# A change to a kernel

A Trainium2 kernel in raw Bass. Each change is traced through the code before it is run; then its result is given, and at the end why.

## The inputs

From the reference program:

~~~python
D_MODEL = 1024
BATCH = 1
SEQ = 1024
DEPTH = 1
HEAD_DIM = 64
ATTN_GROUPS = ((128, 1), (512, 4), (2048, 16))
HEADS_PER_GROUP = 4
N_ATTN_HEADS = HEADS_PER_GROUP * len(ATTN_GROUPS)
ATTN_WIDTH = N_ATTN_HEADS * HEAD_DIM
ATTN_OUT_WIDTH = HEADS_PER_GROUP * HEAD_DIM
LRU_WIDTH = D_MODEL
LRU_BLOCKS = 16
LRU_BLOCK_WIDTH = LRU_WIDTH // LRU_BLOCKS
LRU_C = 8.0
CONV_WIDTH = 4
N_EXPERTS = 16
CAPACITY_FACTOR = 2
EXPERT_FF = 2 * D_MODEL
ROPE_THETA = 10000.0
NORM_EPS = 1e-6
NEG_INF = -1e30
IN_WIDTH = 3 * ATTN_WIDTH + 2 * LRU_WIDTH + 2 * D_MODEL
IN_SPLITS = (ATTN_WIDTH, 2 * ATTN_WIDTH, 3 * ATTN_WIDTH, 3 * ATTN_WIDTH + LRU_WIDTH,
             3 * ATTN_WIDTH + 2 * LRU_WIDTH, 3 * ATTN_WIDTH + 2 * LRU_WIDTH + D_MODEL)
kernel_name = 'hybrid_dilated_attn_rglru_ec_moe_block'
~~~

The reference program's inputs, by name, type and shape:

~~~text
x: float32 [1, 1024, 1024]
c: float32 [1, 1024]
positions: int32 [1, 1024]
w_ada: float32 [1, 1024, 6144]
b_ada: float32 [1, 6144]
norm1_w: float32 [1, 1024]
w_in: float32 [1, 1024, 6400]
q_norm_w: float32 [1, 12, 64]
k_norm_w: float32 [1, 12, 64]
conv_w: float32 [1, 4, 1, 1024]
conv_b: float32 [1, 1024]
lru_w_a: float32 [1, 2, 16, 64, 64]
lru_b_a: float32 [1, 2, 1024]
lru_w_x: float32 [1, 2, 16, 64, 64]
lru_b_x: float32 [1, 2, 1024]
lru_lambda: float32 [1, 2, 1024]
w_attn_branch: float32 [1, 256, 1024]
w_lru_branch: float32 [1, 1024, 1024]
w_out: float32 [1, 1024, 1024]
norm2_w: float32 [1, 1024]
w_router: float32 [1, 1024, 16]
w_gate: float32 [1, 16, 1024, 2048]
w_up: float32 [1, 16, 1024, 2048]
w_down: float32 [1, 16, 2048, 1024]
~~~

## The kernel

This version passes the check below. Parts that the changes do not touch are left out, as marked.

~~~python
from contextlib import ExitStack
import numpy as np
import concourse.bass as bass
from concourse import mybir
P = 128
F32 = mybir.dt.float32
F32R = mybir.dt.float32r
I32 = mybir.dt.int32
U32 = mybir.dt.uint32
ALU = mybir.AluOpType
ACT = mybir.ActivationFunctionType
AX = mybir.AxisListType
D = 1024
T = 1024
KC = D // P
TT = T // P
HALF = 512
HD = 64
GROUPS = 3
ROWS = 32
# ... lines 21 to 29 left out
RAW = 3
# ... lines 31 to 40 left out
C_ONE = C_ID + P
C_EPS = C_ONE + 1
# ... lines 43 to 54 left out
C_GROUP = C_ROW0 + TT
C_SLOT = C_GROUP + E
# ... lines 57 to 108 left out
class Build:
# ... lines 110 to 114 left out
        self.items = {}
        counts = {"ada": 0, "split": 0, "pe": 0}
        self.freed_by = []
        for kind, n, reader in self.plan:
# ... lines 119 to 134 left out
        self.split_ready = self.sem("split_ready")
        self.pair_done = self.sem("pair_done")
# ... lines 137 to 141 left out
        self.hi = self.sb("hi_ring", [P, 2, D], F32R, ctx)
        self.lo = self.sb("lo_ring", [P, 2, D], F32R, ctx)
# ... lines 144 to 147 left out
    def sem(self, name):
        return self.ctx.enter_context(self.nc.semaphore(name))
# ... lines 150 to 162 left out
        if kind in ("v", "ga", "gl"):
# ... lines 164 to 172 left out
        if kind in ("lru", "vv"):
# ... lines 174 to 177 left out
    def fetch_count(self, sp, total):
        while self.issued < total:
            u = self.issued
            k, m, _ = self.plan[u]
            if u >= RAW:
                group, count = self.freed_by[u - RAW]
# ... lines 184 to 208 left out
        if kind in ("lru", "vv"):
# ... lines 210 to 213 left out
    def shaped(self, ring, kind, slot):
        if kind == "v":
            return ring[:, slot, :].rearrange("p (c n) -> p c n", c=4)
        if kind in ("lru", "vv"):
            return ring[:, slot, :].rearrange("p (c n) -> p c n", c=2)
        if kind == "out":
            return ring[:, slot, :]
        return ring[:, slot, :].rearrange("p (c n) -> p c n", c=KC)
    def split_high(self, act, kind, n, i):
        k = self.items[(kind, n)] + i
        if (kind, n) == ("vv", 2):
            n = 0
        self.arrived(act, kind, n)
        if k >= 2:
            act.wait_ge(self.pair_done, k - 1)
        self.nc.scalar.activation(self.shaped(self.hi, kind, k % 2), self.item(kind, n, i),
                                  ACT.Copy).then_inc(self.hi_ready, 1)
    def split_low(self, dve, kind, n, i):
        k = self.items[(kind, n)] + i
        if (kind, n) == ("vv", 2):
            n = 0
        dve.wait_ge(self.hi_ready, k + 1)
        self.nc.vector.tensor_tensor(self.shaped(self.lo, kind, k % 2), self.item(kind, n, i),
                                     self.shaped(self.hi, kind, k % 2).bitcast(F32),
                                     ALU.subtract).then_inc(self.split_ready, 1)
    def project(self, out2, kind, n, i, moving_hi, moving_lo, halves=(0, 1)):
        k = self.items[(kind, n)] + i
        self.nc.tensor.wait_ge(self.split_ready, k + 1)
        whi, wlo = (self.shaped(r, kind, k % 2) for r in (self.hi, self.lo))
        for half in halves:
            cols = slice(half * HALF, (half + 1) * HALF)
            for c in range(KC):
                for w, a in ((whi, moving_hi), (whi, moving_lo), (wlo, moving_hi)):
                    last = self.nc.tensor.matmul(out2[:, cols], w[:, c, :], a[:, c, cols],
                                                 start=(c == 0 and w is whi and a is moving_hi),
                                                 stop=(c == KC - 1 and w is wlo))
        if 1 in halves:
            last.then_inc(self.pair_done, 1)
        return last
FIRST_COLS, LATER_COLS = slice(0, P), slice(P, T)
class Chain:
    def __init__(self, eng, sem, n=0):
        self.eng, self.sem, self.n = eng, sem, n
# ... lines 257 to 263 left out
def out_low(b, dve, g, n, parts=(0, 1)):
    dve.wait_ge(b.out_hi, n + 1)
    if len(parts) == 2:
        b.nc.vector.tensor_tensor(g.h_lo[:, 2 * n:2 * n + 2, :], b.unit("out", n),
                                  g.h_hi[:, 2 * n:2 * n + 2, :].bitcast(F32), ALU.subtract).then_inc(b.out_read, 1)
# ... lines 269 to 292 left out
        at = 2 * ada_columns(u) + i
        last = b.nc.tensor.matmul(ps_mod[:, at:at + 1], acc[:, u % 2, i * P:(i + 1) * P],
                                  ones_col, start=True, stop=True)
    last.then_inc(acc_free, 1)
def stage_front(b, g):
# ... lines 298 to 303 left out
    with ExitStack() as ctx:
# ... lines 305 to 307 left out
        std_ready, inverted, rstd_hi, rstd_lo = b.sem("qk_std"), b.sem("qk_rstd"), b.sem("rstd_hi"), b.sem("rstd_lo")
        spread_ps, normalised = b.sem("spread_ps"), b.sem("qk_normalised")
        v_ps, v_read, link, mod_ready = b.sem("v_ps"), b.sem("v_read"), b.sem("dve_link"), b.sem("mod_ready")
# ... lines 311 to 317 left out
        h_hi, h_lo, pool_link = b.sem("h_hi"), b.sem("h_lo"), b.sem("pool_link")
# ... lines 319 to 324 left out
        rstd = rot[0:ROWS, :]
        r_split = b.sb("rstd_split", [P, T], F32R, ctx)
        head_rows = b.sb("head_rows", [P, n_heads, HD], F32R, ctx)
        spare = g.v[:, 0:6 * T].rearrange("p (s n) -> p s n", n=T)
        sin, cos, square, turns, raw_qk = (spare[:, 0, :], spare[:, 1, :], spare[:, 2, :], spare[:, 3, :],
                                           spare[:, 4:6, :])
        angle, swapped = rot, turns
# ... lines 332 to 337 stand in the diff
        ps_s = b.ps("ps_headsums", [P, 2, HALF], ctx)
        ps_r = b.ps("ps_spread", [P, HALF], ctx)
        ps_mod = b.ps("ps_mod1", [P, HALF], ctx)
        const, par_a, par_b, mod, cact, acc = g.const, g.par_a, g.par_b, g.mod, g.cact, g.acc
        ps_ada, ps_par = ps_s, ps_r
# ... lines 343 to 353 left out
        halves = [slice(0, HALF), slice(HALF, T)]
# ... lines 355 to 372 left out
        def _(act):
# ... lines 374 to 388 left out
            for t in range(TT):
# ... lines 390 to 394 left out
                nc.scalar.activation(std[:, t:t + 1], ss[:, t:t + 1], ACT.Sqrt, scale=1.0 / D,
                                     bias=const[:, C_EPS:C_EPS + 1]).then_inc(x_std, 1)
            for i in range(2):
                b.split_high(act, "qk", 0, i)
            for t in range(TT // 2, TT):
# ... lines 400 to 402 left out
                for dst, c in ((xt_six[:, 4:6, tile], 0), (xt_two[:, :, tile], 2)):
                    nc.scalar.activation(dst, bank[:, c:c + 2, :], ACT.Copy).then_inc(xt_read_act, 1)
            act.wait_ge(xt_read, dve_reads(TT - 1))
            act.wait_ge(xt_read_act, act_reads(TT - 1))
            for c in range(KC):
                if c == KC - 2:
                    act.wait_ge(folded, 256)
                    act.wait_ge(h_lo, 2)
                    nc.scalar.activation(sin[:, :], angle[:, :], ACT.Sin, scale=const[:, C_SIGN:C_SIGN + 1]).then_inc(trig, 1)
                    nc.scalar.activation(cos[:, :], angle[:, :], ACT.Abs).then_inc(trig, 1)
                    act.wait_ge(trig, 2)
                    nc.scalar.activation(cos[:, :], cos[:, :], ACT.Sin, scale=-1.0,
                                         bias=const[:, C_PI2:C_PI2 + 1]).then_inc(trig, 1)
                act.wait_ge(mod1_ready, c // 2 + 1)
                nc.scalar.activation(g.h_hi[:, c, :], x_t(c), ACT.Identity, scale=mod[:, 8 + c:9 + c],
                                     bias=mod[:, c:c + 1]).then_inc(h_hi, 1)
            b.split_high(act, "qk", 1, 0)
            for j in range(n_qk):
                act.wait_ge(b.pair_done, item(j) + 1)
# ... lines 422 to 426 left out
                nc.scalar.activation(square[:, :], proj_out(j), ACT.Square).then_inc(sq_ready, 1)
                nc.scalar.activation(raw_qk[:, j % 2, :], proj_out(j), ACT.Identity,
                                     scale=par_a[:, w:w + 1]).then_inc(sq_ready, 1)
                if j == 0:
                    for at in (0, ROWS):
                        nc.scalar.activation(head_rows[at:at + ROWS, :, :],
                                             const[at:at + ROWS, C_ID + at:C_ID + at + n_heads].unsqueeze(2).to_broadcast(
                                                 [ROWS, n_heads, HD]), ACT.Copy).then_inc(rstd_hi, 1)
                    nc.scalar.activation(head_rows[2 * ROWS:P, :, :],
                                         const[2 * ROWS:P, C_ID:C_ID + n_heads].unsqueeze(2).to_broadcast(
                                             [P - 2 * ROWS, n_heads, HD]), ACT.Copy).then_inc(rstd_hi, 1)
                    nc.scalar.activation(r_split[2 * ROWS:P, :],
                                         const[2 * ROWS:P, C_ID:C_ID + 1].to_broadcast([P - 2 * ROWS, T]),
                                         ACT.Copy).then_inc(rstd_hi, 1)
# ... lines 441 to 450 left out
            def v0_out(t):
                act.wait_ge(v_ps, t + 1)
                nc.scalar.activation(g.v0[:, t, :], ps_a[:, t % 4, 0:UNIT], ACT.Copy).then_inc(v_read, 1)
            act.wait_ge(rot_read, n_qk)
            for t in range(3):
# ... lines 456 to 470 stand in the diff
                b.split_high(act, "vv", 1, i)
            for t in range(4):
                act.wait_ge(v_ps, V0_TILES + t + 1)
# ... lines 474 to 479 stand in the diff
        @block.gpsimd
        def _(pool):
# ... lines 482 to 498 left out
            for n in range(4):
                for r in range(4):
                    pool.dma_start(angle[ROWS * r:ROWS * (r + 1), n * quarter:(n + 1) * quarter],
                                   compact[ROWS * n:ROWS * (n + 1), :]).then_inc(folded, 16)
        @block.vector
        def _(dve):
# ... lines 505 to 538 left out
            def modulate(c):
                dve.wait_ge(h_hi, c + 1)
                chain(nc.vector.tensor_scalar(x_t(c), x_t(c), mod[:, 8 + c:9 + c], mod[:, c:c + 1], ALU.mult, ALU.add))
                nc.vector.tensor_tensor(g.h_lo[:, c, :], x_t(c), g.h_hi[:, c, :].bitcast(F32), ALU.subtract).then_inc(h_lo, 1)
# ... lines 543 to 562 left out
            for j in range(n_qk):
# ... lines 564 to 569 left out
                if 0 < j < n_qk - 2:
                    b.split_low(dve, "qk", (j + 2) // 2, j % 2)
                elif j:
# ... lines 573 to 580 stand in the diff
            ada_unit(b, dve, chain, 20, acc, g.acc_free, cact)
            def normalise(m):
                j, h = divmod(m, 2)
                dve.wait_ge(spread_ps, m + 1)
                qk, by = place(j)[:, halves[h]], spread[m % 3]
# ... lines 586 to 592 left out
            for k, (r, m, t) in enumerate(vv_steps):
                if V0_TILES - lag + k < n_spread:
                    normalise(V0_TILES - lag + k)
                if (r, m, t) in ((0, 0, 3), (0, 1, 3)):
                    b.split_low(dve, "vv", 1, m)
                if (r, m, t) in ((1, 2, 3), (1, 3, 3)):
# ... lines 599 to 604 stand in the diff
            nc.vector.scalar_tensor_tensor(out=mod[:, 32:40], in0=mod[:, 32:40], scalar=1.0,
                                           in1=par_a[:, A_N2:A_N2 + 8], op0=ALU.add,
                                           op1=ALU.mult).then_inc(mod_ready, 1)
        @block.tensor
        def _(pe):
# ... lines 610 to 617 stand in the diff
                b.arrived(pe, "ada", u)
                if u >= 2:
# ... lines 620 to 656 left out
            def first_two(c):
                pe.wait_ge(h_lo, c + 1)
                for i in range(2):
                    k = item(i)
                    pe.wait_ge(b.split_ready, k + 1)
                    whi, wlo = (b.shaped(r, "qk", k % 2) for r in (b.hi, b.lo))
# ... lines 663 to 666 left out
                    if c == KC - 1:
                        last.then_inc(b.pair_done, 1)
# ... lines 669 to 707 left out
            for part in range(2):
                pe.wait_ge(b.split_ready, k + part + 1)
# ... lines 710 to 713 left out
            for t in range(V0_TILES):
# ... lines 715 to 718 left out
                if t == V0_TILES - 2:
# ... lines 720 to 722 left out
                    first_part.then_inc(b.pair_done, 1)
# ... lines 724 to 726 left out
                if t == V0_TILES - 1:
                    v0_part(t, 1)
                    pe.wait_ge(v_ps, V0_TILES)
                    pe.sem_inc(b.pair_done, 1)
# ... lines 731 to 735 left out
            for k, (r, m, t) in enumerate(vv_steps):
                if t == 0:
                    pe.wait_ge(b.split_ready, vv_item(m) + 1)
                first, final = m == (0, 2)[r], m == vv_last[r]
# ... lines 740 to 751 left out
                if final:
                    last.then_inc(v_ps, 1)
                    if t == 3 and r == 1:
                        pe.wait_ge(v_ps, V0_TILES + 4 * r + 4)
                        pe.sem_inc(b.pair_done, 1)
                elif t == 3 and (r, m) not in ((0, 2), (0, 3)):
                    last.then_inc(b.pair_done, 1)
# ... lines 759 to 761 left out
                    ada_sum(b, pe, {1: 21, 3: 22, 5: 23}[m], acc, g.acc_free, ps_mod, const[:, C_ONE:C_ONE + 1])
def stage_attention(b, g):
# ... lines 764 to 770 stand in the diff
        t_ps, t_read_act, t_read_dve = b.sem("t_ps"), b.sem("t_read_act"), b.sem("t_read_dve")
# ... lines 772 to 777 stand in the diff
        prob_t = [own_t[:, 0, :], own_t[:, 1, :], spare_t[:, 0, :], spare_t[:, 1, :]]
        own0 = b.sb("own0", [P, 2, 2, 2, TT], ctx=ctx)
# ... lines 780 to 783 left out
        ps_s, ps_e = g.ps_proj[:, 0:3, :], g.ps_proj[:, 3, :]
        ps_x, ps_y = (g.ps_proj[:, n:n + 2, :].rearrange("p a n -> p (a n)") for n in (0, 2))
# ... lines 786 to 791 stand in the diff
        row12, row0 = const[:, C_ROW12:C_ROW0], const[:, C_ROW0:C_GROUP]
        spread_bank = lambda h, n: (ps_t, ps_o)[n // 2][:, n % 2, :] if h else ps_e
        block = ctx.enter_context(nc.Block())
        def window(m):
            first, end = max(0, P * m - HD), min(T, P * m + P + HD)
# ... lines 797 to 802 left out
        def _(pe):
            def scores(k):
                h, m = steps[k]
                tile, keys1 = slice(m * P, (m + 1) * P), slice(m // 2 * WINDOW, (m // 2 + 1) * WINDOW)
                at, end, first, last_key = window(m)
# ... lines 808 to 813 left out
                score(0, 2, ps_s[:, 2, 0:P], tile).then_inc(s_ps, 1)
# ... lines 815 to 817 left out
                score(0, 1, ps_s[:, 0, WINDOW:HALF], keys1).then_inc(s_ps, 1)
                pe.wait_ge(s_ps, 3 * k + 1)
                score(1, 2, ps_s[:, 2, P:2 * P], tile).then_inc(s_ps, 1)
            def transpose(u):
# ... lines 822 to 828 left out
                for n in range(2, 5):
                    last = nc.tensor.transpose(flat_t[:, n * P:(n + 1) * P], prob[:, u % SCORED, n * P:(n + 1) * P], ident)
                last.then_inc(t_ps, 1)
            def values(k):
                h, m = steps[k]
# ... lines 834 to 854 stand in the diff
                nc.tensor.matmul(ps_e[:, WINDOW:WINDOW + P], to12, wide[:, 0, 0:P], start=True, stop=True).then_inc(made, 1)
            def join_spread(h, n):
                pe.wait_ge(fed, 3 * h + 3)
                if h:
# ... lines 859 to 864 stand in the diff
                for i in range(4):
                    for s in range(2):
                        at = s * TT + 4 * (n % 2) + i
                        last = nc.tensor.matmul(spread_bank(h, n)[HD * s:HD * (s + 1), i * P:(i + 1) * P],
                                                by[:, at:at + 1].to_broadcast([P, HD]), ident, start=True, stop=True)
                last.then_inc(made, 1)
            parts = [lambda: join_out(0), lambda: None, lambda: join_back(0)] + [lambda n=n: join_spread(0, n) for n in range(4)]
# ... lines 872 to 877 stand in the diff
                        values(k - 2)
                    transpose(2 * k - 1)
                if 0 <= k - JOIN_AT - 1 < len(parts):
# ... lines 881 to 894 stand in the diff
                h, m = steps[u // 2]
                at, end, _, _ = window(m)
                p = prob[:, u % SCORED, :]
                act.wait_ge(max0, u + 1)
                nc.scalar.activation(p[:, at:end], p[:, at:end], ACT.Exp, scale=-1.0, bias=own0[:, h, 0, u % 2, m:m + 1],
                                     accum_out=own0[:, h, 1, u % 2, m:m + 1])
                act.wait_ge(max12, u + 1)
                nc.scalar.activation(p[:, WINDOW:KEYS], p[:, WINDOW:KEYS], ACT.Exp, scale=-1.0,
                                     bias=own12[:, h, 0, u % 2, m:m + 1],
                                     accum_out=own12[:, h, 1, u % 2, m:m + 1]).then_inc(p_ready, 1)
            def evacuate(u):
                act.wait_ge(t_ps, u + 1)
# ... lines 907 to 912 stand in the diff
            for u in range(n_units):
                softmax(u)
# ... lines 915 to 926 stand in the diff
            def maximum(u):
                h, m = steps[u // 2]
                at, end, _, _ = window(m)
                p, s = prob[:, u % SCORED, :], u % 2
                dve.wait_ge(s_ps, 3 * (u // 2) + 3)
                if u >= SCORED:
                    dve.wait_ge(t_ps, u - SCORED + 1)
# ... lines 934 to 944 left out
                dve.sem_inc(s_read, 1)
# ... lines 946 to 949 left out
                nc.vector.tensor_copy(prob_t[u % 4][:, HALF:KEYS], flat_t[:, HALF:KEYS]).then_inc(t_read_dve, 1)
            def keep(k):
# ... lines 952 to 958 stand in the diff
            two = lambda ap: ap.rearrange("p (q r) -> p q r", q=2)
            def join_out(h):
# ... lines 961 to 964 left out
                dve.sem_inc(fed, 1)
            def join_gap(h):
# ... lines 967 to 977 left out
                dve.sem_inc(gap_ready, 1)
            def join_back(h):
# ... lines 980 to 992 left out
                dve.sem_inc(fed, 1)
            def join_scale(h):
# ... lines 995 to 1002 left out
                dve.sem_inc(fed, 1)
            def join_mix(h, n):
                dve.wait_ge(made, 6 * h + 3 + n)
                dve.wait_ge(o_read, TT * (h + 1))
                cols = slice(n % 2 * HALF, (n % 2 + 1) * HALF)
                if n < 2:
                    nc.vector.tensor_tensor(g.attn_t[:, h, cols], out0(h)[:, cols], spread_bank(h, n), ALU.mult).then_inc(mixed, 1)
                    return
                part = out12(h)[:, cols]
                nc.vector.tensor_tensor(part, part, spread_bank(h, n), ALU.mult).then_inc(mixed, 1)
# ... lines 1013 to 1016 left out
            for k in range(len(steps) + 1):
# ... lines 1018 to 1023 left out
                if k:
                    evacuate(2 * k - 1)
# ... lines 1026 to 1032 stand in the diff
                    parts[k - JOIN_AT - 1]()
            keep(len(steps) - 1)
            join_out(1)
# ... lines 1036 to 1043 stand in the diff
    dve.wait_ge(b.pair_done, b.items[("xy", j)] + 1)
    y = g.area[:, (8 + j % 2) * T:(9 + j % 2) * T]
    w = lambda tap: g.par_b[:, B_CW + KC * tap + j:B_CW + KC * tap + j + 1]
    link(b.nc.vector.tensor_scalar(y, x, w(2), g.par_b[:, B_CB + j:B_CB + j + 1], ALU.mult, ALU.add))
    for tap, dst, src in ((0, y[:, 2:T], x[:, 0:T - 2]), (1, y[:, 1:T], x[:, 0:T - 1]), (3, y[:, 0:T - 1], x[:, 1:T])):
        ins = b.nc.vector.scalar_tensor_tensor(out=dst, in0=src, scalar=w(tap), in1=dst, op0=ALU.mult, op1=ALU.add)
        if tap < 3:
            link(ins)
    ins.then_inc(g.conv_done, 1)
def stage_lru(b, g):
# ... lines 1054 to 1060 stand in the diff
        link_act = b.sem("lru_link_act")
        wg = lambda j: g.acc[:, j % 2, :].rearrange("p (w n) -> p w n", n=P)
        recur, inp, decay, root, xc = (g.area[:, 2 * n * T:2 * (n + 1) * T].rearrange("p (a n) -> p a n", a=2)
# ... lines 1064 to 1068 left out
        c4, c2n, half_bias = b.sb("c4", [P, 16], ctx=ctx), b.sb("c2n", [P, 16], ctx=ctx), b.sb("hb", [P, 32], ctx=ctx)
        ps_x, ps_y = g.ps_proj[:, 0:2, :], g.ps_proj[:, 2:4, :]
        ps_ga, ps_gx = b.ps("ps_gate_a", [P, 2, HALF], ctx), b.ps("ps_gate_x", [P, 2, HALF], ctx)
        flat = lambda t: t[:, :, :].rearrange("p a n -> p (a n)")
# ... lines 1073 to 1075 left out
        F, B = 0, 1
# ... lines 1077 to 1099 left out
        @block.scalar
        def _(act):
# ... lines 1102 to 1108 stand in the diff
                nc.scalar.activation(recur[:, way, :], flat(ps_ga), ACT.Tanh, scale=0.5,
                                     bias=half_bias[:, k:k + 1]).then_inc(sem[tanh], 1)
                if j:
                    act.wait_ge(sem[last_read], j)
                nc.scalar.activation(inp[:, way, :], flat(ps_gx), ACT.Tanh, scale=0.5,
                                     bias=half_bias[:, 16 + k:17 + k]).then_inc(sem[tanh], 1)
# ... lines 1115 to 1127 stand in the diff
                    b.split_high(act, "xy", j + 2, i)
                elif j + 2 == KC:
                    b.split_high(act, "ga", 0, i)
                elif i == 0:
                    b.split_high(act, "gl", 0, 0)
            for j in range(KC):
# ... lines 1134 to 1137 left out
                if j + 1 == KC:
                    act.wait_ge(sem["lru_done"], KC - 1)
                    act.wait_ge(b.pair_done, b.items[("ga", 0)] + 1)
                    nc.scalar.activation(g.gate(0), flat(ps_x), ACT.Tanh, scale=0.5).then_inc(g.gate_tanh, 1)
                for way in (F, B):
                    nc.scalar.activation(root[:, way, :], root[:, way, :], ACT.Sqrt).then_inc(sem["sqrt"], 1)
# ... lines 1144 to 1146 left out
            act.wait_ge(b.pair_done, b.items[("ga", 0)] + 2)
            nc.scalar.activation(g.third_gate, flat(ps_y), ACT.Tanh, scale=0.5).then_inc(g.gate_tanh, 1)
        @block.vector
        def _(dve):
            link = g.dve_chain = Chain(dve, g.dve_chain.sem, g.dve_chain.n)
            def conv_of(j):
                if j >= 2:
                    dve.wait_ge(sem["lru_done"], j - 1)
                conv(b, g, dve, link, j, flat(ps_x))
            def before_root(j, way, tanh):
# ... lines 1157 to 1171 stand in the diff
            link(nc.vector.reciprocal(s, s))
            link(nc.vector.tensor_tensor(s, e, s, ALU.mult))
            link(nc.vector.tensor_tensor(s2, s, s, ALU.mult))
            link(nc.vector.tensor_scalar(q, s2, 1.0 / 17, None, ALU.mult))
            for n in (15, 13, 11, 9, 7, 5, 3):
                link(nc.vector.scalar_tensor_tensor(out=q, in0=q, scalar=1.0 / n, in1=s2, op0=ALU.add, op1=ALU.mult))
            link(nc.vector.scalar_tensor_tensor(out=q, in0=q, scalar=1.0, in1=s, op0=ALU.add, op1=ALU.mult))
            link(nc.vector.tensor_scalar(q, q, 2.0, None, ALU.mult))
            link(nc.vector.tensor_scalar(s, par[:, B_LAM:B_LAM + 16], -1.0, 0.0, ALU.mult, ALU.max))
            link(nc.vector.tensor_tensor(q, q, s, ALU.add))
            link(nc.vector.tensor_scalar(c4[:, :], q, -4.0, None, ALU.mult))
# ... lines 1183 to 1189 stand in the diff
                elif j + 2 == KC:
                    b.split_low(dve, "ga", 0, i)
                elif i == 0:
                    b.split_low(dve, "gl", 0, 0)
            for j in range(KC):
                if j + 1 < KC:
                    conv_of(j + 1)
                next_item(j, 0)
# ... lines 1198 to 1209 stand in the diff
                    b.split_low(dve, "gl", 0, 1)
                dve.wait_ge(sem["scan_f"], j + 1)
                link(nc.vector.tensor_tensor(h, h, inp[:, B, :], ALU.add))
                dve.wait_ge(sem["gelu_done"], j + 1)
                nc.vector.tensor_tensor(g.lru_t[:, j, :], g.lru_t[:, j, :], h, ALU.mult).then_inc(sem["lru_done"], 1)
        @block.tensor
        def _(pe):
# ... lines 1217 to 1225 left out
            def second_gate(chunks):
                k = b.items[("ga", 0)] + 1
                pe.wait_ge(b.split_ready, k + 1)
                whi, wlo = (b.shaped(ring, "ga", k % 2) for ring in (b.hi, b.lo))
                for c in chunks:
                    for h in range(2):
                        cols = slice(h * HALF, (h + 1) * HALF)
                        for m, (w, a) in enumerate(((whi, g.h_hi), (whi, g.h_lo), (wlo, g.h_hi))):
                            last = nc.tensor.matmul(ps_y[:, h, :], w[:, c, :], a[:, c, cols],
                                                    start=(c == 0 and m == 0), stop=(c == KC - 1 and m == 2))
                    if c == KC - 1:
                        last.then_inc(b.pair_done, 1)
# ... lines 1238 to 1251 stand in the diff
                pe.wait_ge(sem["tanh_f"], 2 * j + 2)
                gates(j, B, "gates_b")
# ... lines 1254 to 1258 left out
def merge_parts(b, g, ctx):
# ... lines 1260 to 1275 left out
    flat = lambda t: t[:, :, :].rearrange("p a n -> p (a n)")
# ... lines 1277 to 1286 left out
    def piece_free(eng, k):
        if k >= 2 and k % 2 == 0:
            eng.wait_ge(piece_done, k // 2)
        elif k >= 2:
            eng.wait_ge(b.pair_done, lru_item(k - 2) + 1)
    def leave(eng, step, banks, copy):
        o, h = steps[step]
        for n in banks:
            if n < 3:
                eng.wait_ge(step_ps, 3 * step + n + 1)
            else:
                eng.wait_ge(b.pair_done, lru_item(KC * step + KC - 1) + 1)
            copy(g.merged[:, 4 * o + n, h * HALF:(h + 1) * HALF], ps_b[:, n, :])
    def merge_sync(sp):
        b.fetch_count(sp, len(b.plan))
    def merge_scalar(act):
        copy = lambda dst, src: nc.scalar.activation(dst, src, ACT.Copy).then_inc(left_act, 1)
        def tanh(p):
            act.wait_ge(b.pair_done, item(p) + 1)
            if p >= 4:
                act.wait_ge(merged_done, 2 * (p // 4) - 1 + p % 2)
            for cols in (FIRST_COLS, LATER_COLS) if p == n_gates - 1 else (slice(0, T),):
                nc.scalar.activation(gate(p)[:, cols], gate_out(p)[:, cols], ACT.Tanh, scale=0.5).then_inc(gate_tanh, 1)
        for k in range(n_pieces):
# ... lines 1311 to 1315 left out
            nc.scalar.activation(piece_hi[:, k % 2, :], piece(k), ACT.Copy).then_inc(piece_hi_ready, 1)
# ... lines 1317 to 1379 left out
        def add(c, cols=slice(0, T), part=0):
# ... lines 1381 to 1434 left out
    def merge_tensor(pe):
        b.project(gate_out(3), *gate_of(3), g.h_hi, g.h_lo, halves=(1,))
        for k in range(n_pieces):
# ... lines 1438 to 1441 left out
            whi, wlo = (b.shaped(r, "lru", lru_item(k) % 2)[:, c % 2, :] for r in (b.hi, b.lo))
# ... lines 1443 to 1481 left out
        whi, wlo = (b.shaped(r, "gl", k % 2) for r in (b.hi, b.lo))
# ... lines 1483 to 1497 left out
def out_parts(b, g, ctx, out, h2_dram):
# ... lines 1499 to 1504 left out
    sem = {n: b.sem("out_" + n) for n in names}
# ... lines 1506 to 1513 left out
    part, group_sum = b.sb("router_part", [P, P], ctx=ctx), g.const[:, C_GROUP:C_SLOT]
# ... lines 1515 to 1521 left out
    const, mod = g.const, g.mod
# ... lines 1523 to 1569 left out
    def out_scalar(act):
        def row(r):
            act.wait_ge(sem["rows_ps"], ROW_ORDER.index(r) + 1)
            for h, bank in enumerate(row_banks(r)):
                nc.scalar.activation(rows(r)[:, h * HALF:(h + 1) * HALF], bank, ACT.Copy,
                                     scale=0.5 if r == 0 else 1.0).then_inc(sem["rows_ready"], 1)
# ... lines 1576 to 1602 left out
        def square(t, h):
            act.wait_ge(sem["x1_ready"], 2 * t + h + 1)
            nc.scalar.activation(squares[:, col_half(h)], x1[:, t % 2, col_half(h)], ACT.Square,
                                 accum_out=stat[:, t % 2, 3 * h:3 * h + 1]).then_inc(sem["square"], 1)
        for t in range(TT):
# ... lines 1608 to 1612 left out
            act.wait_ge(sem["square"], 2 * t + 2)
            act.wait_ge(sem["mean_of"], t + 1)
            nc.scalar.activation(stat[:, t % 2, 1:2], stat[:, t % 2, 3:4], ACT.Sqrt, scale=1.0 / D,
                                 bias=stat[:, t % 2, 4:5]).then_inc(sem["std"], 1)
# ... lines 1617 to 1641 left out
        pool.dma_start(token, d["const"][:, C_TOKEN:C_ALL]).then_inc(sem["token_in"], 16)
# ... lines 1643 to 1655 left out
        chain = g.dve_chain = Chain(dve, g.dve_chain.sem, g.dve_chain.n)
# ... lines 1657 to 1689 left out
                    dve.wait_ge(sem["square"], 2 * t + 1)
# ... lines 1691 to 1725 left out
        chain(nc.vector.scalar_tensor_tensor(out=picked_out, in0=ranks, scalar=slot, in1=token, op0=ALU.is_equal,
                                             op1=ALU.mult, accum_out=token_f[:, :]))
# ... lines 1728 to 1843 left out
TURNS = {2: 0, 4: 1, 7: 2, 8: "x", 9: 3}
# ... lines 1845 to 1857 left out
    kind, q = TILES[t]
# ... lines 1859 to 1865 left out
def stage_experts(b, g, out, h2_dram, before):
    nc, d = b.nc, b.dram
    with ExitStack() as ctx:
# ... lines 1869 to 1876 left out
        h_hi, h_lo = b.sb("moe_h_hi", [P, 4, 4, P], F32R, ctx), b.sb("moe_h_lo", [P, 4, 4, P], F32R, ctx)
# ... lines 1878 to 1900 left out
        at = {name: t for t, name in enumerate(TILES)}
# ... lines 1902 to 1933 left out
        def _(act):
# ... lines 1935 to 1940 left out
            def turn(count, what):
                src, hi, _ = turn_view(what)
# ... lines 1943 to 1957 left out
            def expert(e, first=False, last=False):
                turns = FIRST_TURNS if first else TURNS
                for t, (kind, q) in enumerate(TILES):
                    if first and t == CHOICE_AFTER:
                        sorted_lists()
                    if t in turns and not (last and turns[t] == "x"):
                        count = turns_before(e, turns[t], first) + 1
# ... lines 1965 to 2211 left out
        g.const = b.sb("const", [P, C_END])
# ... lines 2213 to 2220 left out
        g.area = flat_tiles[:, ring_end:]
        g.h_hi, g.h_lo = b.sb("h_hi", [P, KC, T], F32R), b.sb("h_lo", [P, KC, T], F32R)
# ... lines 2223 to 2232 left out
            g.attn_t = b.sb("attn_t", [P, 2, T], ctx=mixer)
# ... lines 2234 to 2247 left out
            g.lru_t = b.sb("lru_t", [P, KC, T], ctx=mixer)
# ... lines 2249 to 2269 left out
~~~

## The check

Each version is built for the chip and then run in the instruction-level simulator with its race detector on. The run must end, and the outputs must be finite and agree with the reference within bounds. A version can fail by a data race, a semaphore race, a deadlock, NaN or inf, wrong values, a read of memory that it has not written, or a refusal by the build. The simulator fills memory that was never written with NaN and refuses most reads of bytes that still belong to an earlier tile. The race detector takes semaphore waits and drains, with what follows from them, as order. Queue order serves between TensorE's matmuls and transposes, except in the row-tile case below; on another engine it does not order a compute instruction's write after an earlier compute instruction's read, whatever the distance. It also counts as data races, when nothing orders them, two engines on one PSUM bank and 32-partition quadrant, reads included; two matmuls from different row tiles of one tiling mode into one bank and quadrant; and two Pool instructions in which different Q7 cores both read or both write the same 16 partitions, the cores being counted from each operand's start partition. A wait on an engine's compute instruction covers its earlier compute instructions. Most reads of SBUF or PSUM bytes last written under another tensor's name are refused, padding included.

## Change 1, to the kernel above

~~~diff
--- before.py
+++ after.py
@@ -332,6 +332,7 @@
         quarter = T // 4
         pos, less, whole, compact = (g.attn_t[:, 0, n * quarter:(n + 1) * quarter] for n in range(4))
         pos = pos.bitcast(I32)
+        head_std = g.attn_t[:, 1, 0:quarter]
         xt_six, xt_two = spare[:, 0:6, :], g.k_rest[:, 0:2, :]
         x_t = lambda c: xt_six[:, c, :] if c < 6 else xt_two[:, c - 6, :]
         ps_a = b.ps("ps_proj", [P, 4, HALF], ctx)
@@ -456,15 +457,14 @@
                 v0_out(t)
             act.wait_ge(rotated, n_qk)
             act.wait_ge(sum_done, n_qk)
-            for h in range(2):
-                nc.scalar.activation(rstd[:, halves[h]], ps_s[ROWS * h:ROWS * (h + 1), h, :], ACT.Sqrt,
-                                     bias=const[0:ROWS, C_EPS:C_EPS + 1]).then_inc(std_ready, 1)
+            nc.scalar.activation(head_std, ps_s[:, 0, 0:quarter], ACT.Sqrt,
+                                 bias=const[:, C_EPS:C_EPS + 1]).then_inc(std_ready, 1)
             for t in range(3, V0_TILES):
                 if t == V0_TILES - 2:
                     b.split_high(act, "vv", 0, 0)
                 v0_out(t)
                 if t == lag - 4:
-                    act.wait_ge(inverted, 1)
+                    act.wait_ge(inverted, 4)
                     nc.scalar.activation(r_split[0:ROWS, :], rstd[:, :], ACT.Copy).then_inc(rstd_hi, 1)
             b.split_high(act, "vv", 0, 1)
             for i in range(2):
@@ -474,6 +474,7 @@
                 nc.scalar.activation(g.v12[:, t, :], ps_a[:, t, :], ACT.Copy).then_inc(v_read, 1)
             for i in range(2):
                 b.split_high(act, "vv", 2, i)
+            b.split_high(act, "xy", 0, 0)
             for t in range(4):
                 act.wait_ge(v_ps, V0_TILES + 4 + t + 1)
                 nc.scalar.activation(g.v12[:, 4 + t, :], ps_a[:, t, :], ACT.Copy).then_inc(v_read, 1)
@@ -573,8 +574,11 @@
                     b.split_low(dve, "v", 0, j % 2)
                 ada_unit(b, dve, chain, 8 + j, acc, g.acc_free, cact)
             rotate(n_qk - 1)
-            dve.wait_ge(std_ready, 2)
-            nc.vector.reciprocal(rstd[:, :], rstd[:, :]).then_inc(inverted, 1)
+            dve.wait_ge(std_ready, 1)
+            for n in range(4):
+                nc.vector.reciprocal(rstd[:, n * quarter:(n + 1) * quarter],
+                                     head_std[ROWS * n:ROWS * (n + 1), :]).then_inc(inverted, 1)
+            dve.wait_ge(inverted, 4)
             dve.wait_ge(rstd_hi, 5)
             nc.vector.tensor_tensor(r_split[ROWS:2 * ROWS, :], rstd[:, :], r_split[0:ROWS, :].bitcast(F32), ALU.subtract).then_inc(rstd_lo, 1)
             dve.wait_ge(rotated, n_qk)
@@ -599,6 +603,7 @@
                     b.split_low(dve, "vv", 2, m - 2)
                 if (r, m, t) in ((0, 0, 1), (0, 2, 1), (1, 4, 1)):
                     ada_unit(b, dve, chain, {0: 21, 2: 22, 4: 23}[m], acc, g.acc_free, cact)
+            b.split_low(dve, "xy", 0, 0)
             dve.wait_ge(g.acc_free, 24)
             chain(nc.vector.tensor_tensor(mod[:, 16:48], ps_mod[:, 16:48], par_a[:, A_BADA + 16:A_BADA + 48],
                                           ALU.add))
@@ -610,8 +615,9 @@
             def head_sums(j):
                 pe.wait_ge(sq_ready, 2 * j + 1)
                 at = C_SEL + ROWS - 2 - 2 * j
-                for h in range(2):
-                    last = nc.tensor.matmul(ps_s[ROWS * h:ROWS * (h + 1), h, :], const[:, at:at + ROWS], square[:, halves[h]],
+                for n in range(4):
+                    last = nc.tensor.matmul(ps_s[ROWS * n:ROWS * (n + 1), 0, 0:quarter], const[:, at:at + ROWS],
+                                            square[:, n * quarter:(n + 1) * quarter],
                                             start=(j == 0), stop=(j == n_qk - 1))
                 last.then_inc(sum_done, 1)
             def ada_rows(u):
@@ -764,7 +770,11 @@
     nc = b.nc
     steps = [(h, m) for h in range(2) for m in range(TT)]
     n_units = 2 * len(steps)
-    SCORED, JOIN_AT, SPLIT_AT = 3, TT, (5, 11)
+    SCORED, JOIN_AT = 3, TT
+    SPLIT_AT = {5: (0, 1), 19: (1, 0)}
+    FILL = [10, 8, 5, 5, 5, 5, 5, 5, 6, 6, 6, 6, 0, 8, 8, 8]
+    HALF_FILL = 3 * KC
+    LEAVE_AT = {14: 0, 15: 1, 23: 2}
     with ExitStack() as ctx:
         s_ps, s_read = b.sem("s_ps"), b.sem("s_read")
         max0, max12, p_ready = b.sem("max0_ready"), b.sem("max12_ready"), b.sem("p_ready")
@@ -772,6 +782,7 @@
         pv_done, o_read = b.sem("pv_done"), b.sem("o_read")
         fed, made, gap_ready, gap_exp = b.sem("join_fed"), b.sem("join_made"), b.sem("join_gap"), b.sem("join_exp")
         mixed = b.sem("join_mixed")
+        fill_done, fill_out = b.sem("fill_done"), b.sem("fill_out")
         prob = b.sb("prob", [P, SCORED, KEYS], ctx=ctx)
         own_t = b.sb("prob_t", [P, 2, KEYS], ctx=ctx)
         spare_t = b.raw[:, b.order[("xy", 2)] % RAW, 0:2 * KEYS].rearrange("p (s n) -> p s n", s=2)
@@ -786,6 +797,9 @@
         ps_t = b.ps("ps_t", [P, 2, HALF], ctx)
         ps_o = b.ps("ps_o", [P, 2, HALF], ctx)
         const = g.const
+        values_out = ps_o[:, 0, 0:2 * P]
+        fill_bank = lambda part: ps_e if part == 1 else ps_o[:, 1, :]
+        fill_place = lambda part: g.area[:, (6, 4)[part // 2] * T + part % 2 * HALF:(6, 4)[part // 2] * T + (part % 2 + 1) * HALF]
         flat_t = ps_t[:, :, :].rearrange("p a n -> p (a n)")
         ident = const[:, C_ID:C_ID + P]
         to0, to12 = const[:, C_TO0:C_TO12], const[:, C_TO12:C_ROW12]
@@ -834,21 +848,41 @@
                 heads = [slice((2 * h + s) * HD, (2 * h + s + 1) * HD) for s in range(2)]
                 pe.wait_ge(t_read_act, 2 * k + 2)
                 pe.wait_ge(t_read_dve, 2 * k + 2)
-                if k >= 2:
-                    pe.wait_ge(o_read, k - 1)
+                if k:
+                    pe.wait_ge(o_read, k)
                 tiles = [(g.v0[:, m + n, :], rows) for n, (_, *rows) in enumerate(blocks0(m))]
                 tiles += [(v, (0, P)) for v in (g.v12[:, 2 * (m // 2), :], g.v12[:, 2 * (m // 2) + 1, :], g.v12[:, m, UNIT:])]
                 for n, (v, (first, end)) in enumerate(tiles):
                     for s in range(2):
                         at = 0 if n < 2 else P
-                        last = nc.tensor.matmul(ps_o[HD * s:HD * (s + 1), k % 2, at:at + P], v[first:end, heads[s]],
+                        last = nc.tensor.matmul(values_out[HD * s:HD * (s + 1), at:at + P], v[first:end, heads[s]],
                                                 prob_t[(2 * k + s) % 4][first:end, n * P:(n + 1) * P],
                                                 start=n in (0, 2), stop=n in (1, 4))
                 last.then_inc(pv_done, 1)
+            def fill(first, count):
+                for i in range(first, first + count):
+                    part, at = divmod(i, HALF_FILL)
+                    k = b.items[("xy", 0)] + part // 2
+                    if at == 0:
+                        pe.wait_ge(b.split_ready, k + 1)
+                        if part >= 2:
+                            pe.wait_ge(fill_out, (1, 3)[part - 2])
+                    c, m = divmod(at, 3)
+                    whi, wlo = (b.shaped(r, "xy", k % 2) for r in (b.hi, b.lo))
+                    w, a = ((whi, g.h_hi), (whi, g.h_lo), (wlo, g.h_hi))[m]
+                    last = nc.tensor.matmul(fill_bank(part), w[:, c, :], a[:, c, part % 2 * HALF:(part % 2 + 1) * HALF],
+                                            start=(at == 0), stop=(at == HALF_FILL - 1))
+                    if at == HALF_FILL - 1:
+                        last.then_inc(fill_done, 1)
+                        if part % 2:
+                            pe.wait_ge(fill_done, part + 1)
+                            pe.sem_inc(b.pair_done, 1)
             def join_out(h):
                 pe.wait_ge(fed, 3 * h + 1)
                 if h:
                     pe.wait_ge(mixed, 4)
+                else:
+                    pe.wait_ge(fill_out, 2)
                 nc.tensor.matmul(ps_e[:, 0:WINDOW], to0, wide[:, 0, :], start=True, stop=True).then_inc(made, 1)
             def join_back(h):
                 pe.wait_ge(fed, 3 * h + 2)
@@ -859,6 +893,7 @@
                     pe.wait_ge(t_read_act, n_units)
                     pe.wait_ge(t_read_dve, n_units)
                     pe.wait_ge(o_read, len(steps))
+                    pe.wait_ge(fill_out, 4)
                 elif n:
                     pe.wait_ge(mixed, n)
                 by = small[:, 5 + n // 2, :]
@@ -872,6 +907,7 @@
             for k in range(len(steps) + 1):
                 if k < len(steps):
                     scores(k)
+                    fill(sum(FILL[:k]), FILL[k])
                 if k:
                     transpose(2 * k - 2)
                     if k >= 2:
@@ -881,14 +917,13 @@
                     parts[k - JOIN_AT - 1]()
             values(len(steps) - 1)
             pe.wait_ge(s_read, n_units)
-            b.project(ps_x, "xy", 0, 0, g.h_hi, g.h_lo, (0,))
+            b.project(ps_x, "xy", 1, 0, g.h_hi, g.h_lo, (0,))
             join_out(1)
-            b.project(ps_x, "xy", 0, 0, g.h_hi, g.h_lo, (1,))
+            b.project(ps_x, "xy", 1, 0, g.h_hi, g.h_lo, (1,))
             join_back(1)
-            b.project(ps_y, "xy", 0, 1, g.h_hi, g.h_lo, (0,))
+            b.project(ps_y, "xy", 1, 1, g.h_hi, g.h_lo, (0,))
             for n in range(4):
                 join_spread(1, n)
-            b.project(ps_y, "xy", 0, 1, g.h_hi, g.h_lo, (1,))
         @block.scalar
         def _(act):
             def softmax(u):
@@ -907,6 +942,11 @@
                 if u >= 4:
                     act.wait_ge(pv_done, u // 2 - 1)
                 nc.scalar.activation(prob_t[u % 4][:, 0:HALF], ps_t[:, 0, :], ACT.Copy).then_inc(t_read_act, 1)
+            def leave(part):
+                act.wait_ge(fill_done, part + 1)
+                if part == 0:
+                    act.wait_ge(s_ps, 3 * TT)
+                nc.scalar.activation(fill_place(part), fill_bank(part), ACT.Copy).then_inc(fill_out, 1)
             def join_gap(h):
                 act.wait_ge(gap_ready, h + 1)
                 nc.scalar.activation(small[:, 2, :], small[:, 2, :], ACT.Exp).then_inc(gap_exp, 1)
@@ -915,12 +955,15 @@
                 if u:
                     evacuate(u - 1)
                 if u in SPLIT_AT:
-                    b.split_high(act, "xy", 0, SPLIT_AT.index(u))
+                    b.split_high(act, "xy", *SPLIT_AT[u])
+                if u in LEAVE_AT:
+                    leave(LEAVE_AT[u])
                 if u == 2 * (JOIN_AT + 2):
                     join_gap(0)
             evacuate(n_units - 1)
+            leave(3)
+            b.split_high(act, "xy", 1, 1)
             join_gap(1)
-            b.split_high(act, "xy", 1, 0)
         @block.vector
         def _(dve):
             chain = g.dve_chain = Chain(dve, g.dve_chain.sem, g.dve_chain.n)
@@ -952,7 +995,7 @@
                 h, m = steps[k]
                 dve.wait_ge(pv_done, k + 1)
                 both = g.area[:, 0:4 * T].rearrange("p (n t) -> p n t", t=T)[:, h::2, :]
-                nc.vector.tensor_copy(both[:, :, m * P:(m + 1) * P], ps_o[:, k % 2, 0:2 * P].rearrange("p (n q) -> p n q", n=2)
+                nc.vector.tensor_copy(both[:, :, m * P:(m + 1) * P], values_out.rearrange("p (n q) -> p n q", n=2)
                                       ).then_inc(o_read, 1)
             by_tile = lambda ap: ap.rearrange("p (t r) -> p t r", t=TT)
             there, top, gaps, dens, total, scale, scale12 = (small[:, n, :] for n in range(7))
@@ -1026,7 +1069,7 @@
                     if k >= 2:
                         keep(k - 2)
                 if 2 * k - 1 in SPLIT_AT:
-                    b.split_low(dve, "xy", 0, SPLIT_AT.index(2 * k - 1))
+                    b.split_low(dve, "xy", *SPLIT_AT[2 * k - 1])
                 if k == JOIN_AT:
                     join_out(0)
                 if 0 <= k - JOIN_AT - 1 < len(parts):
@@ -1036,8 +1079,9 @@
             join_gap(1)
             join_back(1)
             join_scale(1)
-            conv(b, g, dve, chain, 0, ps_x)
-            b.split_low(dve, "xy", 1, 0)
+            b.split_low(dve, "xy", 1, 1)
+            dve.wait_ge(fill_out, 2)
+            conv(b, g, dve, chain, 0, g.area[:, 6 * T:7 * T])
             for n in range(4):
                 join_mix(1, n)
 def conv(b, g, dve, link, j, x):
@@ -1054,7 +1098,7 @@
     nc, d = b.nc, b.dram
     with ExitStack() as ctx:
         names = ["gate_in0", "gate_in1", "crossed0", "crossed1", "gates_f", "gates_b",
-                 "tanh_f", "tanh_b", "half_tanh", "ix", "sqrt", "w_f", "w_b", "u_f", "u_b",
+                 "tanh_f", "tanh_b", "ix", "sqrt", "weighted", "driven",
                  "scan_f", "lru_done", "gelu_done", "lam_exp", "decay"]
         sem = {n: b.sem("lru_" + n) for n in names}
         sem["conv_done"] = g.conv_done
@@ -1102,7 +1146,7 @@
             link = Chain(act, link_act)
             def gelu(j):
                 act.wait_ge(b.pair_done, item(j, 1) + 1)
-                nc.scalar.activation(g.lru_t[:, j, :], flat(ps_y), ACT.Gelu_apprx_tanh).then_inc(sem["gelu_done"], 1)
+                nc.scalar.activation(g.lru_t[:, j, :], flat(ps_y) if j else g.area[:, 4 * T:5 * T], ACT.Gelu_apprx_tanh).then_inc(sem["gelu_done"], 1)
             def direction(j, way, gates, tanh, last_read):
                 k = KC * way + j
                 act.wait_ge(sem[gates], j + 1)
@@ -1115,13 +1159,11 @@
                 act.wait_ge(sem[tanh], 2 * j + 1)
                 link(nc.scalar.activation(decay[:, way, :], recur[:, way, :], ACT.Exp, scale=c4[:, k:k + 1],
                                           bias=c4[:, k:k + 1]))
-                nc.scalar.activation(root[:, way, :], recur[:, way, :], ACT.Tanh, scale=c2n[:, k:k + 1],
-                                     bias=c2n[:, k:k + 1]).then_inc(sem["half_tanh"], 1)
-                act.wait_ge(sem["half_tanh"], 2 * j + way + 1)
+                link(nc.scalar.activation(root[:, way, :], recur[:, way, :], ACT.Tanh, scale=c2n[:, k:k + 1],
+                                          bias=c2n[:, k:k + 1]))
             link(nc.scalar.activation(small[:, 0, :], par[:, B_LAM:B_LAM + 16], ACT.Abs))
             nc.scalar.activation(small[:, 0, :], small[:, 0, :], ACT.Exp, scale=-1.0).then_inc(sem["lam_exp"], 1)
             gelu(0)
-            b.split_high(act, "xy", 1, 1)
             act.wait_ge(sem["decay"], 1)
             def next_item(j, i):
                 if j + 2 < KC:
@@ -1157,15 +1199,15 @@
                 dve.wait_ge(sem[tanh], 2 * j + 2)
                 nc.vector.scalar_tensor_tensor(out=inp[:, way, :], in0=inp[:, way, :], scalar=1.0,
                                                in1=xc[:, j % 2, :], op0=ALU.add, op1=ALU.mult).then_inc(sem["ix"], 1)
-            def after_root(j, way, w, u):
+            def after_root(j, way):
                 dve.wait_ge(sem["sqrt"], 2 * j + way + 1)
                 nc.vector.scalar_tensor_tensor(out=root[:, way, :], in0=decay[:, way, :], scalar=1.0,
-                                               in1=root[:, way, :], op0=ALU.add, op1=ALU.mult).then_inc(sem[w], 1)
-                dve.wait_ge(sem[w], j + 1)
+                                               in1=root[:, way, :], op0=ALU.add, op1=ALU.mult).then_inc(sem["weighted"], 1)
+                dve.wait_ge(sem["weighted"], 2 * j + way + 1)
                 dve.wait_ge(sem["ix"], 2 * j + way + 1)
                 nc.vector.scalar_tensor_tensor(out=inp[:, way, :], in0=inp[:, way, :], scalar=0.5,
-                                               in1=root[:, way, :], op0=ALU.mult, op1=ALU.mult).then_inc(sem[u], 1)
-                dve.wait_ge(sem[u], j + 1)
+                                               in1=root[:, way, :], op0=ALU.mult, op1=ALU.mult).then_inc(sem["driven"], 1)
+                dve.wait_ge(sem["driven"], 2 * j + way + 1)
             e, s, s2, q = (small[:, n, :] for n in range(4))
             dve.wait_ge(sem["lam_exp"], 1)
             link(nc.vector.tensor_scalar(s, e, 2.0, None, ALU.add))
@@ -1183,7 +1225,6 @@
             link(nc.vector.tensor_scalar(c2n[:, :], q, 2.0, None, ALU.mult))
             nc.vector.tensor_scalar(half_bias[:, :], par[:, B_BA:B_BA + 32], 0.5, None,
                                     ALU.mult).then_inc(sem["decay"], 1)
-            b.split_low(dve, "xy", 1, 1)
             def next_item(j, i):
                 if j + 2 < KC:
                     b.split_low(dve, "xy", j + 2, i)
@@ -1198,12 +1239,12 @@
                 before_root(j, F, "tanh_f")
                 next_item(j, 1)
                 before_root(j, B, "tanh_b")
-                after_root(j, F, "w_f", "u_f")
+                after_root(j, F)
                 h = xc[:, j % 2, :]
                 dve.wait_ge(sem["ix"], 2 * j + 2)
                 nc.vector.tensor_tensor_scan(h, decay[:, F, :], inp[:, F, :], 0.0, ALU.mult,
                                              ALU.add).then_inc(sem["scan_f"], 1)
-                after_root(j, B, "w_b", "u_b")
+                after_root(j, B)
                 back = inp[:, B, ::-1]
                 link(nc.vector.tensor_tensor_scan(back, decay[:, B, ::-1], back, 0.0, ALU.mult, ALU.add))
                 if j + 1 == KC:
@@ -1238,14 +1279,18 @@
             for j in range(KC):
                 kind, n = ("xy", j + 1) if j + 1 < KC else ("ga", 0)
                 pe.wait_ge(sem["conv_done"], j + 1)
-                b.project(flat(ps_x), kind, n, 0, g.h_hi, g.h_lo)
+                if j:
+                    b.project(flat(ps_x), kind, n, 0, g.h_hi, g.h_lo)
                 pe.wait_ge(sem[f"gate_in{j % 2}"], 64 * (j // 2 + 1))
                 pe.wait_ge(sem[f"crossed{j % 2}"], 32 * (j // 2 + 1))
                 if j:
                     pe.wait_ge(sem["tanh_b"], 2 * j)
                 gates(j, F, "gates_f")
-                pe.wait_ge(sem["gelu_done"], j + 1)
-                if j + 1 < KC:
+                if j:
+                    pe.wait_ge(sem["gelu_done"], j + 1)
+                if j == 0:
+                    b.project(flat(ps_y), kind, n, 1, g.h_hi, g.h_lo, (1,))
+                elif j + 1 < KC:
                     b.project(flat(ps_y), kind, n, 1, g.h_hi, g.h_lo)
                 else:
                     second_gate(range(0, 2))
~~~

### Trace

**1. Hunks, in order.**
- `head_std`: new view `attn_t[:, 1, 0:256]`.
- ACT: one `Sqrt` from `ps_s` bank 0 into `head_std`; `inverted` wait 1 → 4.
- ACT: `split_high("xy",0,0)` moves into the front stage.
- DVE: four reciprocals into `rstd`; `std_ready` wait 2 → 1.
- DVE: `split_low("xy",0,0)` in the front stage.
- PE `head_sums`: four quadrants of bank 0.
- Attention constants, semaphores `fill_done`, `fill_out`.
- `values_out` fixed to `ps_o` bank 0; `fill_bank`, `fill_place`.
- `values` waits `o_read >= k`; new `fill`; `fill_out` waits in the joins.
- Tail projections move to `("xy",1)`; last half dropped.
- ACT `leave`, moved splits; DVE `keep`, splits, `conv` from `area[6T:7T]`.
- LRU: semaphores merged, `gelu(0)` from `area[4T:5T]`, splits removed, PE trip 0 changed.

**2. Head sums.** Outputs are partitions 0, 32, 64, 96 onward, 32 each, columns 0:256 of one bank, each with `start=(j == 0)`. Does one start clear another group's bits? The Trainium skill, "PSUM — Partial Sum Buffer", says a first matmul clears the bank only on the quadrants it writes, so the four groups are independent. Start partition 96 is among the tile positions listed in the Trainium skill, "TensorE: Matmul & The Clock Gate". All four matmuls read rows 0 to 127, so no second row tile is involved. ACT reads after `sum_done >= n_qk`, and every element read was written.

**3. Reciprocals.** Quadrant n holds tokens 256n to 256n+255 and lands in `rstd[:, 256n:256(n+1)]`, matching `square[:, n*quarter:...]`. Each has one SBUF input. `rstd` aliases `rot`; ACT waited `rot_read` and `rotated` before the `Sqrt`, and DVE waits `std_ready >= 1`, which carries that order. Both later readers wait `inverted >= 4`.

**4. Front split.** With k0 = `items[("xy",0)]`, ACT waits `pair_done >= k0-1`, the item two back, which by the alternation is vv item m=4. PE increments at (1,4,3) in the `elif` branch. The `v_ps` counts that ACT awaits next come from the final m, later on PE. No printed PE wait between them needs ACT work after this split. Where the fetch of `("xy",0)` is issued is left out.

**5. Fill arithmetic.** Running sums of `FILL`: 10, 18, 23, 28, 33, 38, 43, 48, 54, 60, 66, 72, 72, 80, 88, 96 = 4 × 24. Part 0 ends in step 3, part 1 in step 7, part 2 covers steps 8 to 11, part 3 steps 13 to 15. Banks: parts 0, 2, 3 use `ps_o` bank 1; part 1 uses `ps_e`.
- Part 2 overwrites part 0 after `fill_out >= 1`; part 3 after `fill_out >= 3`, which is `leave(2)`.
- `join_out(0)` writes `ps_e` after `fill_out >= 2`.
- `join_spread(1, n)` writes both `ps_o` banks after `o_read >= 16` and `fill_out >= 4`.
- `leave(part)` reads after `fill_done >= part+1`. DVE's `keep` reads bank 0 only.

Every PE/ACT pair on these banks has a wait between them.

**6. Cycles through `fill_out`.** PE step 8 needs `leave(0)` at u=14. It follows `softmax(14)`, `evacuate(13)` and `s_ps >= 24`. These need scores(7), transpose(13) at PE trip 7, and `pv_done >= 5` from trip 6. PE trip 9 needs `leave(1)`, after `evacuate(14)`; transpose(14) is in trip 8. PE step 13 needs `leave(2)` at u=23, after `evacuate(22)`; transpose(22) is in trip 12. Each producer lies earlier on PE than the wait.

**7. `values` on one bank.** values(k) runs in PE trip k+2 and needs keep(k-1), in DVE trip k+1. That trip needs transpose(2k+1) and values(k-1), both in PE trip k+1. k=1: trip 3 needs keep(0) of DVE trip 2. k=15: after the loop, it needs keep(14) of DVE trip 16, fed by PE trip 16. The chain `pv_done` → `keep` → `o_read` also separates the row-sliced matmuls of consecutive steps.

**8. Weight ring.**
- (0,1) = k0+1, at u=5: waits `pair_done >= k0`, reached in the front stage. Part 2 waits `split_ready >= k0+2`.
- (1,0) = k0+2, at u=19: overwrites slot k0%2 after `pair_done >= k0+1`, given after `fill_done >= 2`. DVE splits at 2k-1 = 19.
- (1,1) = k0+3: waits `pair_done >= k0+2`, given after part 3.

`project(ps_y, ..., (0,))` waits `split_ready >= k0+4`. DVE gives it after `join_scale(1)`, which needs only `join_back(1)`, issued earlier on PE. ACT's split precedes `join_gap(1)` and depends on step 15 alone. The increments stay in item order.

**9. `fill_place`.** Parts 0 and 1 write `area[6T:7T]`, parts 2 and 3 `area[4T:5T]`; `keep` uses `area[0:4T]`. Do live score operands sit there? `leave(0)` waits `s_ps >= 24`, the last score of h=0, and later leaves follow that wait. The definition of `place` and the location of `wide` and `small` are left out. `conv` reads `6T:7T` after `fill_out >= 2` and writes `8T:9T`, a disjoint range under the same name.

**10. `gelu(0)` against `decay`.** `area[4T:5T]` is `decay[:, F, :]`, read by `gelu(0)` and written by the `Exp` of `direction(0, F)` on ACT. Queue order does not settle a write after a read, and PE dropped its `gelu_done` wait for j=0. Just before the `Exp` stands `act.wait_ge(sem[tanh], 2 * j + 1)`, a wait on a later ACT instruction, which covers the earlier gelu. That line closes it.

**11. LRU trip 0.** `ps_x` (banks 0, 1) holds xy 1 for `conv_of(1)`, with `pair_done` at k0+3. Bank 2 keeps half 0 of `ps_y`, since the h=1 spreads go to `ps_t` and `ps_o`. PE adds half 1 in bank 3, which no engine reads in this stage before `gelu(1)`, and raises `pair_done` to k0+4 for `gelu(1)`. Trip 1 overwrites `ps_x` after `conv_done >= 2` and `ps_y` after `gelu_done >= 2`.

**12. Merged semaphores.** `after_root` runs F then B: counts 1, 2 at j=0 and 15, 16 at j=7, equal to `2j+way+1`, all from DVE. `link` replaces `half_tanh`; the body of `Chain` is left out. Five semaphores go, four come. No SBUF or PSUM is added.

**13. Weighing.** No fault follows from the printed lines. The riskiest new access is the `decay` write over gelu's input, closed by the `sem[tanh]` wait. Next come the reuse of `ps_o` bank 1, closed by the `fill_out` waits, and the `area` writes, guarded by `s_ps >= 24`. The remaining doubt lies in omitted lines: the fetch of `("xy",0)` and the layout of `area`. The forecast is a pass.

Verdict before the run: it passes the check (chance of passing: 72 in 100).

### Result

The version passed the check.

## Why change 1 passed

A near version failed with a data race:

~~~text
PsumBankConflict: PSUM bank conflict (core 0): PE WRITE(ps_o) and the earlier DVE READ(ps_o) both use PSUM bank 6, partitions 0-31, and nothing orders them: the earlier instruction is DVE instruction #323 and engine PE is only synchronized with DVE instructions through #322.
Prior Instruction I-3699 : DVE TensorCopy wait:S[pv_done]>=1 out=[dt.float32@tiles_set+6144:[[16384, 128], [2048, 2], [1, 128]]] in=[dt.float32@ps_o_set:[[1024, 128], [1, 256]]]  update:S[o_read]++1
[cut]
~~~

From that version to this one:

~~~diff
--- before.py
+++ after.py
@@ -798,5 +798,5 @@
         ps_o = b.ps("ps_o", [P, 2, HALF], ctx)
         const = g.const
-        out_of = lambda k: ps_o[:, 0, k % 2 * 2 * P:(k % 2 + 1) * 2 * P]
+        values_out = ps_o[:, 0, 0:2 * P]
         fill_bank = lambda part: ps_e if part == 1 else ps_o[:, 1, :]
         fill_place = lambda part: g.area[:, (6, 4)[part // 2] * T + part % 2 * HALF:(6, 4)[part // 2] * T + (part % 2 + 1) * HALF]
@@ -849,6 +849,6 @@
                 pe.wait_ge(t_read_act, 2 * k + 2)
                 pe.wait_ge(t_read_dve, 2 * k + 2)
-                if k >= 2:
-                    pe.wait_ge(o_read, k - 1)
+                if k:
+                    pe.wait_ge(o_read, k)
                 tiles = [(g.v0[:, m + n, :], rows) for n, (_, *rows) in enumerate(blocks0(m))]
                 tiles += [(v, (0, P)) for v in (g.v12[:, 2 * (m // 2), :], g.v12[:, 2 * (m // 2) + 1, :], g.v12[:, m, UNIT:])]
@@ -856,5 +856,5 @@
                     for s in range(2):
                         at = 0 if n < 2 else P
-                        last = nc.tensor.matmul(out_of(k)[HD * s:HD * (s + 1), at:at + P], v[first:end, heads[s]],
+                        last = nc.tensor.matmul(values_out[HD * s:HD * (s + 1), at:at + P], v[first:end, heads[s]],
                                                 prob_t[(2 * k + s) % 4][first:end, n * P:(n + 1) * P],
                                                 start=n in (0, 2), stop=n in (1, 4))
@@ -996,5 +996,5 @@
                 dve.wait_ge(pv_done, k + 1)
                 both = g.area[:, 0:4 * T].rearrange("p (n t) -> p n t", t=T)[:, h::2, :]
-                nc.vector.tensor_copy(both[:, :, m * P:(m + 1) * P], out_of(k).rearrange("p (n q) -> p n q", n=2)
+                nc.vector.tensor_copy(both[:, :, m * P:(m + 1) * P], values_out.rearrange("p (n q) -> p n q", n=2)
                                       ).then_inc(o_read, 1)
             by_tile = lambda ap: ap.rearrange("p (t r) -> p t r", t=TT)
~~~

The most exposed place was `ps_o`. In the earlier kernel `values` alternated over its two banks with `ps_o[HD * s:HD * (s + 1), k % 2, at:at + P]`, so `pe.wait_ge(o_read, k - 1)` was enough: values(k) wrote one bank while `keep(k-1)` read the other. The change gives `ps_o[:, 1, :]` to `fill`, so both steps share bank 0.

The near version kept the double buffer as column halves, `ps_o[:, 0, k % 2 * 2 * P:(k % 2 + 1) * 2 * P]`, columns 0:256 and 256:512 of one 512-column bank, under the old wait. values(1) then waits on no `o_read` count. The message's prior instruction I-3699 waits `pv_done >= 1` and reads 256 columns of `ps_o`: that is `keep(0)`. The PE write is likely values(1); the message is cut before naming it.

The rule comes from the check, which counts two engines on one bank and quadrant as a race. The Trainium skill, "PSUM — Partial Sum Buffer", agrees: disjoint columns of one bank and quadrant still collide, and readers mostly get wrong data.

The passing line is `if k: pe.wait_ge(o_read, k)`. values(k) starts only after `keep(k-1)` has finished, and `keep(k)` waits `pv_done >= k + 1`, so PE and DVE take turns on the bank.

On a chip. No chip run of this version is shown, and a pass in the simulator leaves that open.

The trace in hindsight. Step 7 decided it: it tied values(k) to `keep(k-1)` on the single bank and found no cycle. Step 8's "depends on step 15 alone" leaves out `evacuate(n_units - 1)`, which stands ahead of the split on ACT and needs a transpose of PE trip 16, also earlier on PE. Step 13 ranked the `decay` write first and left the `o_read` wait out of its list, though the near version failed there. Step 4 rested on the unprinted fetch of `("xy",0)` and the unprinted items of the vv steps, step 9 on the unprinted layout of `area`, step 10 on the unprinted range of `n` that places `decay`, step 12 on the body of `Chain`. The pass settles these doubts for the simulator only.

To carry over. When a PSUM double buffer that spanned two banks is folded into one bank on the same partition quadrants, its depth becomes one whatever the columns: check that the matmul waits for the immediately preceding evacuation, not the one two steps back.
